# A change to a kernel

A Trainium2 kernel in Tile. Each change is traced through the code before it is run; then its result is given, and at the end why.

## The inputs

From the reference program:

~~~python
D_MODEL = 1024
BATCH = 1
SEQ = 512
DEPTH = 2
CHUNK = 64
N_A_LAYERS = DEPTH // 2
N_B_LAYERS = DEPTH - N_A_LAYERS
A_HEADS = 8
A_KEY_DIM = 128
A_VAL_DIM = D_MODEL // A_HEADS
A_FORGET_DIM = A_HEADS * A_KEY_DIM
A_IN_DIM = 2 * A_FORGET_DIM + 2 * D_MODEL
B_HEADS = 16
B_HEAD_DIM = D_MODEL // B_HEADS
B_DIM = B_HEADS * B_HEAD_DIM
B_PAST_CHUNKS = 8
B_BAND = (B_PAST_CHUNKS + 1) * CHUNK
REL_CLIP = 256
N_REL = REL_CLIP + CHUNK
FFN_DIM = -(-8 * D_MODEL // (3 * 256)) * 256
NORM_EPS = 1e-6
N_MOD = 6
MASK_VALUE = -1e30
MIN_FORGET = 1e-30
kernel_name = "yoco_hgrn2_chunk_band_attention_trunk"
_drawn_inputs = setup_inputs
def setup_inputs(seed: int = 0) -> dict:
    key = jax.random.key(seed)
    ks = jax.random.split(key, 24)
    f32 = jnp.float32
    nrm = lambda k, shape, s: jax.random.normal(k, shape, f32) * s
    D = D_MODEL
    return {
        "x": nrm(ks[0], (BATCH, SEQ, D), 1.0),
        "c": nrm(ks[1], (BATCH, D), 1.0),
        "mod_w": nrm(ks[2], (DEPTH, D, N_MOD * D), 0.5 * D ** -0.5),
        "mod_b": nrm(ks[3], (DEPTH, N_MOD * D), 0.02),
        "norm_mix": 1.0 + nrm(ks[4], (DEPTH, D), 0.02),
        "norm_ffn": 1.0 + nrm(ks[5], (DEPTH, D), 0.02),
        "ffn_w_in": nrm(ks[6], (DEPTH, D, 2 * FFN_DIM), D ** -0.5),
        "ffn_w_out": nrm(ks[7], (DEPTH, FFN_DIM, D), FFN_DIM ** -0.5),
        "a_w_in": nrm(ks[8], (N_A_LAYERS, D, A_IN_DIM), D ** -0.5),
        "a_w_out": nrm(ks[9], (N_A_LAYERS, D, D), D ** -0.5),
        "a_lb": nrm(ks[10], (N_A_LAYERS, A_FORGET_DIM), 1.0),
        "a_out_norm": 1.0 + nrm(ks[11], (N_A_LAYERS, A_VAL_DIM), 0.02),
        "kv_norm": 1.0 + nrm(ks[12], (D,), 0.02),
        "kv_mod_w": nrm(ks[13], (D, 2 * D), 0.5 * D ** -0.5),
        "kv_mod_b": nrm(ks[14], (2 * D,), 0.02),
        "kv_w": nrm(ks[15], (D, 2 * B_DIM), D ** -0.5),
        "b_w_q": nrm(ks[16], (N_B_LAYERS, D, B_DIM), D ** -0.5),
        "b_w_o": nrm(ks[17], (N_B_LAYERS, B_DIM, D), B_DIM ** -0.5),
        "b_rel_bias": nrm(ks[18], (N_B_LAYERS, N_REL, B_HEADS), 0.5),
        "final_norm": 1.0 + nrm(ks[19], (D,), 0.02),
    }
def setup_inputs(seed=0):
    import zlib
    import numpy as np
    out = dict(_drawn_inputs(seed))
    spreads = {}
    factors = {'norm_mix': 8.0,
     'norm_ffn': 6.835,
     'a_out_norm': 8.0,
     'kv_norm': 8.0,
     'kv_mod_b': 8.0,
     'b_rel_bias': 2.705,
     'final_norm': 2.838}
    for name, (base, spread) in spreads.items():
        noise = np.random.default_rng([zlib.crc32(name.encode()), seed]).standard_normal(out[name].shape)
        drawn = base * np.exp(spread * noise) if base else spread * noise
        out[name] = __import__('jax').numpy.asarray(drawn.astype(out[name].dtype))
    for name, factor in factors.items():
        out[name] = (out[name] * factor).astype(out[name].dtype)
    return out
~~~

## The kernel

This version passes the check below. Parts that the changes do not touch are left out, as marked.

~~~python
from contextlib import ExitStack
from itertools import chain as _chain
import numpy as np
import concourse.bass as bass
import concourse.tile as tile
from concourse import mybir
from concourse._compat import with_exitstack
F32 = mybir.dt.float32
F32R = mybir.dt.float32r
U8 = mybir.dt.uint8
AF = mybir.ActivationFunctionType
ALU = mybir.AluOpType
P = 128
D = 1024
S = 512
KT = D // P
NB = S // P
FF = 2816
FT = FF // P
AH = 8
BH = 16
BD = 64
NREL = 320
EPS = 1e-6
NEG = -1e30
MIN_FORGET = 1e-30
C_C = 0
C_MB = 8
C_KVB = C_MB + 96
C_NM = C_KVB + 16
C_NF = C_NM + 16
C_KVN = C_NF + 16
C_FIN = C_KVN + 8
C_LB = C_FIN + 8
C_ON = C_LB + 8
NCOL = C_ON + 1
FAST = (1,)
PLAIN = 3
SPLIT_NOW = 4
CUT, WRITE_AT = 256, 11
FINE = (0, 1, 2, 4, 8, 16)
V1_AFTER, CREDIT, RATES = 1, 3.0, (3.5, 16, 2.0, 56, 1.5)
KEEP = 3
EARLY = (3, 5)
GATES = {1: (), 2: (0,), 3: (1, 2), 4: (3,)}
@with_exitstack
def trunk(ctx: ExitStack, tc: tile.TileContext, d, out):
    nc = tc.nc
    T, A, V, G = nc.tensor, nc.scalar, nc.vector, nc.gpsimd
    cst = ctx.enter_context(tc.tile_pool(name="cst", bufs=1))
    wp = ctx.enter_context(tc.tile_pool(name="wp", bufs=3))
    sm = ctx.enter_context(tc.tile_pool(name="sm", bufs=3))
    pp = ctx.enter_context(tc.tile_pool(name="pp", bufs=8, space=bass.MemoryType.PSUM))
    def bank(name):
        return pp.tile([P, S], F32, tag="ps", name=name)
    cols = cst.tile([P, NCOL], F32, tag="cols", name="cols")
    nc.sync.dma_start(cols, d["cols"])
    ident = cst.tile([P, P], F32, tag="ident", name="ident")
    nc.sync.dma_start(ident, d["ident"])
    h = [cst.tile([P, S], F32, tag=f"h{j}", name=f"h{j}") for j in range(KT)]
    for j in range(KT):
        nc.sync.dma_start(h[j], d["xT"][j * P:(j + 1) * P, :])
    ones = cst.tile([P, P], F32, tag="ones", name="ones")
    V.memset(ones, 1.0)
    mean_col = cst.tile([P, 1], F32, tag="mean", name="mean")
    V.memset(mean_col, 1.0 / D)
    eps = cst.tile([P, 1], F32, tag="eps", name="eps")
    V.memset(eps, EPS)
    nhalf = cst.tile([P, 8], F32, tag="nhalf", name="nhalf")
    V.memset(nhalf, -0.5)
    lb = cst.tile([P, AH], F32, tag="lb", name="lb")
    oml = cst.tile([P, AH], F32, tag="oml", name="oml")
    lbt = sm.tile([P, AH], F32, tag="lbt", name="lbt")
    V.tensor_sub(lbt, cols[:, C_LB:C_LB + AH], cols[:, C_LB:C_LB + AH])
    lbe = sm.tile([P, AH], F32, tag="lbe", name="lbe")
    A.activation(lbe, lbt, AF.Exp)
    lbr = sm.tile([P, AH], F32, tag="lbr", name="lbr")
    V.reciprocal(lbr, lbe)
    lbs = sm.tile([P, AH], F32, tag="lbs", name="lbs")
    V.tensor_mul(lbs, lbe, lbr)
    V.tensor_sub(lb, lbs, lbs)
    V.tensor_scalar(oml, lb, -1.0, 1.0, op0=ALU.mult, op1=ALU.add)
    cact = cst.tile([P, KT], F32, tag="cact", name="cact")
    csig = sm.tile([P, KT], F32, tag="csig", name="csig")
    A.activation(csig, cols[:, C_C:C_C + KT], AF.Sigmoid)
    V.tensor_mul(cact, cols[:, C_C:C_C + KT], csig)
    def split(raw, nk, n, nm, tag):
        wh = wp.tile([P, nk, n], F32R, tag=tag + "h", name=f"{nm}_h")
        wl = wp.tile([P, nk, n], F32R, tag=tag + "l", name=f"{nm}_l")
        A.activation(wh, raw, AF.Copy)
        V.tensor_sub(wl, raw, wh)
        return wh, wl
    plan = weight_plan(d)
    ready = {}
    shifts, partial = {}, {}
    state = {"loaded": 0, "split": 0, "used": 0}
    raws = {}
    LOAD_AHEAD, SPLIT_AHEAD = 2, 1
    def load(n):
        while state["loaded"] < min(n, len(plan)):
            key, src, nk, n_ = plan[state["loaded"]]
            nm = "_".join(str(x) for x in key)
            raws[key] = wp.tile([P, nk, n_], F32, tag="raw", name=f"r_{nm}")
            nc.sync.dma_start(raws[key], src)
            state["loaded"] += 1
    def fetch(i, ahead):
        load(i + LOAD_AHEAD + 1)
        while state["split"] < min(i + ahead + 1, len(plan)) and plan[state["split"]][0][-1] not in ("c1", "c2"):
            key, _, nk, n = plan[state["split"]]
            nm = "_".join(str(x) for x in key)
            raw = raws.pop(key)
            ready[key] = split(raw, nk, n, nm, "w")
            if key in shifts:
                sh = shifts[key]
                pa = sm.tile([P, P], F32, tag="wsh", name=f"wsh_{nm}", bufs=2)
                V.tensor_scalar_mul(pa, raw[:, 0, :], sh[:, 0:1])
                for kt in range(1, nk):
                    V.scalar_tensor_tensor(pa, raw[:, kt, :], sh[:, kt:kt + 1], pa, op0=ALU.mult, op1=ALU.add)
                partial[key] = pa
            state["split"] += 1
    def weight(key, ahead=SPLIT_AHEAD):
        assert plan[state["used"]][0] == key, (plan[state["used"]][0], key)
        fetch(state["used"], ahead)
        state["used"] += 1
        return ready.pop(key)
    def take(key):
        assert plan[state["used"]][0] == key, (plan[state["used"]][0], key)
        load(state["used"] + LOAD_AHEAD + 1)
        state["used"] += 1
        state["split"] = state["used"]
        return raws.pop(key)
    def mm3(ps, w, kt, u, start, stop):
        wh, wl = w
        uh, ul = u
        T.matmul(ps, wh[:, kt, :], uh, start=start, stop=False)
        T.matmul(ps, wh[:, kt, :], ul, start=False, stop=False)
        T.matmul(ps, wl[:, kt, :], uh, start=False, stop=stop)
    def proj(key, u, res, kts=range(KT)):
        w = weight(key)
        ps = bank("_".join(str(x) for x in key))
        for kt in range(KT):
            mm3(ps, w, kt, u[kt], kt == 0, kt == KT - 1)
            if kt == KT - 1:
                res.append(ps)
            yield
    def proj_tok(key, u, res):
        pss = [bank("_".join(str(x) for x in key) + f"_{b}") for b in range(NB)]
        for kp in range(KT // 2):
            wh, wl = weight(key + (kp,))
            for k2 in range(2):
                kt = 2 * kp + k2
                uh, ul = u[kt]
                for b in range(NB):
                    c = slice(b * P, (b + 1) * P)
                    T.matmul(pss[b], uh[:, c], wh[:, k2, :], start=kt == 0, stop=False)
                    T.matmul(pss[b], uh[:, c], wl[:, k2, :], start=False, stop=False)
                    T.matmul(pss[b], ul[:, c], wh[:, k2, :], start=False, stop=kt == KT - 1)
                    if kt == KT - 1 and b == NB - 1:
                        res += pss
                    yield
    def usplit(pool, tag, src, nm):
        uh = pool.tile([P, S], F32R, tag=tag + "h", name=nm + "h")
        ul = pool.tile([P, S], F32R, tag=tag + "l", name=nm + "l")
        A.activation(uh, src, AF.Copy)
        V.tensor_sub(ul, src, uh)
        return uh, ul
    def square_into(acc, j, nm, c=slice(0, S)):
        if j == 0:
            A.activation(acc[:, c], h[0][:, c], AF.Square)
            return
        sq = sm.tile([P, S], F32, tag="sq", name=f"{nm}_sq{j}_{c.start}", bufs=2)
        if j < KT - 1 or nm == "n0":
            A.activation(sq[:, c], h[j][:, c], AF.Square)
        else:
            V.tensor_mul(sq[:, c], h[j][:, c], h[j][:, c])
        V.tensor_add(acc[:, c], acc[:, c], sq[:, c])
    def mean_square(acc, nm, b0=0, b1=NB):
        pst = bank(f"{nm}_ss{b0}")
        for b in range(b0, b1):
            T.matmul(pst[:, b:b + 1], acc[:, b * P:(b + 1) * P], mean_col, start=True, stop=True)
        return pst
    def rstd(pst, nm, b0=0, b1=NB):
        n = b1 - b0
        ms = sm.tile([P, NB], F32, tag="ms", name=f"{nm}_ms{b0}")
        A.activation(ms[:, 0:n], pst[:, b0:b1], AF.Identity, bias=eps)
        rs = sm.tile([P, NB], F32, tag="rs", name=f"{nm}_rs{b0}")
        G.tensor_tensor(rs[:, 0:n], ms[:, 0:n], nhalf[:, 0:n], op=ALU.pow)
        return rs
    def bcast(rs, nm, b0=0, b1=NB):
        n = b1 - b0
        dg = sm.tile([P, NB, P], F32, tag="ut", name=f"{nm}_dg{b0}", bufs=2)
        rb = bank(f"{nm}_rb{b0}")
        for b in range(n):
            V.tensor_scalar_mul(dg[:, b, :], ident, rs[:, b:b + 1])
            T.matmul(rb[:, b * P:(b + 1) * P], ones, dg[:, b, :], start=True, stop=True)
        return rb[:, 0:n * P]
    def rstd_bcast(pst, nm, b0=0, b1=NB):
        return bcast(rstd(pst, nm, b0, b1), nm, b0, b1)
    def scaled(j, a, nm):
        uh = cst.tile([P, S], F32R, tag=f"uh{j}", name=f"{nm}h{j}", bufs=1)
        ul = cst.tile([P, S], F32R, tag=f"ul{j}", name=f"{nm}l{j}", bufs=1)
        state["scaled"] = A.activation(uh, h[j], AF.Identity, scale=a)
        V.scalar_tensor_tensor(ul, h[j], a, uh, op0=ALU.mult, op1=ALU.subtract)
        return uh, ul
    def early_pair(keys, us, acc, nm):
        ws = [weight(k) for k in keys]
        pss = [bank("e_" + "_".join(str(x) for x in k)) for k in keys]
        def go(k0, k1):
            for kt in range(k0, k1):
                for w, ps in zip(ws, pss):
                    mm3(ps, w, kt, us[kt], kt == 0, kt == KT - 1)
        go(0, EARLY[0])
        pst = mean_square(acc, nm)
        go(EARLY[0], EARLY[1])
        rb = rstd_bcast(pst, nm)
        go(EARLY[1], KT)
        pb = bank(nm + "_b")
        for i, k in enumerate(keys):
            T.matmul(pb[:, i:i + 1], partial.pop(k), ones[:, 0:1], start=True, stop=True)
        bs = sm.tile([P, 2], F32, tag="ebias", name=nm + "_bias")
        V.tensor_copy(bs, pb[:, 0:2])
        rbs = sm.tile([P, S], F32, tag="sq", name=nm + "_rbs", bufs=2)
        A.activation(rbs, rb, AF.Copy)
        outs = []
        for i, ps in enumerate(pss):
            t = sm.tile([P, S], F32, tag="et", name=f"{nm}_z{i}", bufs=2)
            V.tensor_mul(t, ps, rbs)
            outs.append((t, bs[:, i:i + 1]))
        return outs, rb
    def modulated(pool, tag, j, rb, a, sh, nm):
        t = sm.tile([P, S], F32, tag="ut", name=f"{nm}_t{j}", bufs=2)
        V.scalar_tensor_tensor(t, h[j], a, rb, op0=ALU.mult, op1=ALU.mult)
        uh = pool.tile([P, S], F32R, tag=f"{tag}h{j}", name=f"{nm}h{j}", bufs=1)
        ul = pool.tile([P, S], F32R, tag=f"{tag}l{j}", name=f"{nm}l{j}", bufs=1)
        state["modulated_act"] = A.activation(uh, t, AF.Identity, bias=sh)
        state["modulated"] = V.scalar_tensor_tensor(ul, t, sh, uh, op0=ALU.add, op1=ALU.subtract)
        return uh, ul
    def mod_vector(i, bcol, mc):
        raw = sm.tile([P, KT], F32, tag="mcol", name=f"mcol{i}", bufs=2)
        for j in range(KT):
            mw = mp.tile([P, D], F32, tag="mraw", name=f"mw{i}_{j}", bufs=2)
            nc.sync.dma_start(mw, d["modw"][i, j])
            with tc.issue_after(state["mods_after"].ins):
                V.scalar_tensor_tensor(mw, mw, 1.0, crow, op0=ALU.mult, op1=ALU.mult, accum_out=raw[:, j:j + 1])
            yield
        V.tensor_add(mc, raw, cols[:, bcol:bcol + KT])
    def drain(gen):
        for _ in gen:
            pass
    def gain_scale(gcol, sc, nm):
        a = cst.tile([P, KT], F32, tag=nm, name=nm)
        V.scalar_tensor_tensor(a, sc, 1.0, cols[:, gcol:gcol + KT], op0=ALU.add, op1=ALU.mult)
        return a
    def residual(j, ps, g, c=slice(0, S)):
        V.scalar_tensor_tensor(h[j][:, c], ps[:, c], g[:, j:j + 1], h[j][:, c], op0=ALU.mult, op1=ALU.add)
    def fast_inputs(fp, rb, a, sh, nm):
        his, los, ss = [], [], []
        for j in range(KT // 2):
            x = fp.tile([P, 4, S // 2], F32, tag=f"ab{j}", name=f"{nm}_x{j}")
            s = fp.tile([P, 4, S // 2], F32, tag=f"ab{4 + j}", name=f"{nm}_s{j}")
            hi = fp.tile([P, 8, S // 2], F32R, tag=f"uo{j}", name=f"{nm}_h{j}")
            lo = [cst.tile([P, 2, S // 2], F32R, tag=f"u{'hl'[q % 2]}{2 * j + q // 2}", name=f"{nm}_l{j}_{q}", bufs=1)
                  for q in range(4)]
            for e in range(2):
                k = 2 * j + e
                t = bank(f"{nm}_t{k}")
                q = slice(2 * e, 2 * e + 2)
                V.scalar_tensor_tensor(t, h[k], a[:, k:k + 1], rb, op0=ALU.mult, op1=ALU.mult)
                t = t.rearrange("p (a c) -> p a c", a=2)
                A.activation(hi[:, q, :], t, AF.Identity, bias=sh[:, k:k + 1])
                V.scalar_tensor_tensor(lo[e], t, sh[:, k:k + 1], hi[:, q, :], op0=ALU.add, op1=ALU.subtract)
                A.activation(x[:, q, :], t, AF.Identity, bias=sh[:, k:k + 1])
            G.tensor_tensor(s[:, 0, :], x[:, 0, :], x[:, 2, :], op=ALU.add)
            G.tensor_tensor(s[:, 2, :], x[:, 1, :], x[:, 0, :], op=ALU.subtract)
            G.tensor_tensor(s[:, 1, :], s[:, 0, :], x[:, 1, :], op=ALU.subtract)
            G.tensor_tensor(s[:, 3, :], x[:, 3, :], s[:, 1, :], op=ALU.subtract)
            his.append(hi)
            los.append(lo)
            ss.append(s)
        def sums(j):
            A.activation(his[j][:, 4:8, :], ss[j], AF.Copy)
            for q in range(2, 4):
                V.tensor_sub(los[j][q], ss[j][:, 2 * q - 4:2 * q - 2, :], his[j][:, 2 * q:2 * q + 2, :])
        return his, los, sums
    def ffn(layer, z0, u, g2, side, finish):
        nm = f"f{layer}"
        fast = layer in FAST
        with tc.tile_pool(name=nm, bufs=1) as fp:
            a = []
            raw_a = {}
            if fast:
                his, los, sums = fast_inputs(fp, *u, nm)
                def slot(j, s):
                    return his[j][:, s, :], los[j][s // 2][:, s % 2, :]
                u = [(his[k // 2][:, 2 * (k % 2):2 * (k % 2) + 2, :].rearrange("p a c -> p (a c)"),
                      los[k // 2][k % 2].rearrange("p a c -> p (a c)")) for k in range(KT)]
            def activated(n):
                if not fast or n < SPLIT_NOW:
                    return sm.tile([P, S], F32, tag="sq", name=f"{nm}_at{n}", bufs=2)
                g, e = divmod(n - SPLIT_NOW, 2)
                if e == 0:
                    raw_a[g] = fp.tile([P, 2, S], F32, tag=f"ab{g}", name=f"{nm}_ar{g}")
                return raw_a[g][:, e, :]
            def kept(n, at):
                a.append(usplit(fp, f"a{n}", at, f"{nm}_a{n}") if not fast or n < SPLIT_NOW else at)
            for n in range(PLAIN if fast else FT):
                sg = sm.tile([P, S], F32, tag="ut", name=f"{nm}_s{n}", bufs=2)
                at = activated(n)
                if n == 0:
                    (tg, bg), (tu, bu) = z0
                    A.activation(sg, tg, AF.Silu, bias=bg)
                    V.scalar_tensor_tensor(at, tu, bu, sg, op0=ALU.add, op1=ALU.mult)
                else:
                    res = []
                    drain(proj((nm, n, 0), u, res))
                    next(side, None)
                    next(side, None)
                    drain(proj((nm, n, 1), u, res))
                    next(side, None)
                    A.activation(sg, res[0], AF.Silu)
                    V.tensor_mul(at, res[1], sg)
                kept(n, at)
                if fast and n:
                    for j in range(2 * n - 2, 2 * n):
                        sums(j)
            if fast:
                fast_tiles(fp, nm, slot, activated, kept, side)
            room = [(f"uo{j}", 2) for j in range(4)] + [("x1", 1), ("x2", 1)] + [(f"ab{g}", 1) for g in range(9)]
            places = []
            def parts(k):
                if isinstance(a[k], tuple):
                    return a[k]
                if not places:
                    tag, m = room.pop(0)
                    t = fp.tile([P, 2 * m, S], F32R, tag=tag, name=f"{nm}_p{k}")
                    places.extend((t[:, 2 * i, :], t[:, 2 * i + 1, :]) for i in range(m))
                ah, al = places.pop(0)
                A.activation(ah, a[k], AF.Copy)
                V.tensor_sub(al, a[k], ah)
                a[k] = ah, al
                return a[k]
            chunks = ((0, 8), (8, 8), (16, 6))
            if fast:
                pss = [bank(f"{nm}_o{n}_0") for n in range(2)]
                for ci, (k0, nk) in enumerate(chunks):
                    ws = [weight((nm, "o", n, ci)) for n in range(2)]
                    for kt in range(nk):
                        k = k0 + kt
                        if k + 1 < FT:
                            parts(k), parts(k + 1)
                        for w, ps in zip(ws, pss):
                            mm3(ps, w, kt, a[k], k == 0, k == FT - 1)
                    next(side, None)
                    next(side, None)
                for n, ps in enumerate(pss):
                    residual(n, ps, g2)
                    later = finish(n, slice(0, S))
            for n in range(2 if fast else 0, KT):
                ws = []
                cuts = (slice(0, S),) if n < KT - 1 or not layer else (slice(0, CUT), slice(CUT, S))
                for c in cuts:
                    ps = bank(f"{nm}_o{n}_{c.start}")
                    for ci, (k0, nk) in enumerate(chunks):
                        if c.start == 0:
                            ws.append(weight((nm, "o", n, ci)))
                        for kt in range(nk):
                            k = k0 + kt
                            if c.start and k in later:
                                later.pop(k)()
                            mm3(ps[:, c], ws[ci], kt, [x[:, c] for x in a[k]], k == 0, k == FT - 1)
                        next(side, None)
                    residual(n, ps, g2, c)
                    later = finish(n, c)
            drain(side)
    def fast_tiles(fp, nm, slot, activated, kept, side):
        H = S // 2
        ops = {}
        def halves(key, raw, n_):
            wh = wp.tile([P, n_, 4, P], F32R, tag="wh", name=f"{key}_h")
            wl = wp.tile([P, n_, 4, P], F32R, tag="wl", name=f"{key}_l")
            A.activation(wh, raw, AF.Copy)
            V.tensor_sub(wl, raw, wh)
            return [(wh[:, i], wl[:, i]) for i in range(n_)]
        def prepare(n):
            m = f"{nm}_{n}"
            c1 = take((nm, n, "c1")).rearrange("p (o j) c -> p o j c", o=2)
            c2 = take((nm, n, "c2")).rearrange("p (o j) c -> p o j c", o=2)
            x1 = fp.tile([P, 2, 4, P], F32, tag="x1", name=f"{m}_x1")
            x2 = fp.tile([P, 2, 4, P], F32, tag="x2", name=f"{m}_x2")
            b11, b21, b22, b12 = c1[:, 0], c1[:, 1], c2[:, 0], c2[:, 1]
            t2, t1, t3, t4 = x1[:, 0], x1[:, 1], x2[:, 0], x2[:, 1]
            ops[n, 1], ops[n, 2] = halves(f"{m}_w1", c1, 2)
            V.tensor_sub(t1, b12, b11)
            V.tensor_sub(t2, b22, t1)
            yield
            ops[n, 6], ops[n, 5] = halves(f"{m}_w2", x1, 2)
            V.tensor_sub(t3, b22, b12)
            V.tensor_sub(t4, b21, t2)
            yield
            ops[n, 7], ops[n, 4] = halves(f"{m}_w3", x2, 2)
            yield
            ops[n, 3], = halves(f"{m}_w4", c2[:, 0:1], 1)
            yield
        def stream():
            for n in range(PLAIN, FT):
                yield from prepare(n)
        def product(n, i, ps, s, start, stop):
            wh, wl = ops.pop((n, i))
            for j in range(4):
                uh, ul = slot(j, s)
                f = start and j == 0
                T.matmul(ps, wh[:, j, :], uh, start=f, stop=False, skip_group_check=True)
                T.matmul(ps, wh[:, j, :], ul, start=False, stop=False, skip_group_check=True)
                T.matmul(ps, wl[:, j, :], uh, start=False, stop=stop and j == 3, skip_group_check=True)
        chunks = stream()
        done = {"n": 0}
        def ahead(upto):
            while done["n"] < upto and next(chunks, chunks) is not chunks:
                done["n"] += 1
        AHEAD = 2
        for i, n in enumerate(range(PLAIN, FT)):
            at = activated(n)
            r1, r2, r3 = (bank(f"{nm}_r{q}_{n}")[:, 0:H] for q in (1, 2, 3))
            pu = sm.tile([P, 2, H], F32, tag="ut", name=f"{nm}_pu{n}", bufs=2)
            qu = sm.tile([P, 2, H], F32, tag="et", name=f"{nm}_qu{n}", bufs=2)
            p1, u2, p5, u3 = pu[:, 0, :], pu[:, 1, :], qu[:, 0, :], qu[:, 1, :]
            row1, row2 = at[:, H:S], at[:, 0:H]
            ahead(4 * i + 1 + AHEAD)
            product(n, 1, r1, 1, True, True)
            A.activation(p1, r1, AF.Copy)
            product(n, 2, r3, 3, True, True)
            ahead(4 * i + 2 + AHEAD)
            V.tensor_add(p1, r3, p1)
            A.activation(p1, p1, AF.Silu)
            product(n, 6, r1, 5, False, True)
            A.activation(u2, r1, AF.Copy)
            product(n, 5, r2, 4, True, True)
            A.activation(p5, r2, AF.Copy)
            ahead(4 * i + 3 + AHEAD)
            product(n, 7, r1, 6, False, True)
            A.activation(u3, r1, AF.Copy)
            ahead(4 * i + 4 + AHEAD)
            product(n, 3, r2, 7, False, True)
            V.tensor_add(row2, u3, p5)
            V.tensor_add(row1, r2, u2)
            V.tensor_mul(row1, row1, p1)
            product(n, 4, r1, 2, False, True)
            A.activation(p5, r1, AF.Silu)
            V.tensor_mul(row2, row2, p5)
            kept(n, at)
            next(side, None)
        fetch(state["used"] - 1, 1)
    mods = ctx.enter_context(ExitStack())
    mp = mods.enter_context(tc.tile_pool(name="mods", bufs=2))
    crow = mp.tile([P, D], F32, tag="crow", name="crow", bufs=1)
    mix = ctx.enter_context(ExitStack())
    hp = mix.enter_context(tc.tile_pool(name="hgrn", bufs=1))
    up = cst
    acc = sm.tile([P, S], F32, tag="nacc", name="acc0", bufs=1)
    first = [bank(f"first{i}") for i in range(6)]
    NDEF, FB_AT = 6, 6
    fall = hp.tile([P, 5, 6, P], F32, tag="vt", name="fall")
    fraw, mrow, wfs, u, us_t = {}, {}, {}, {}, {}
    def load_mod(j, v):
        if v and j < 4:
            mrow[j, v] = hp.tile([P, D], F32, tag=("ks", "f")[j % 2], name=f"mrow{v}_{j}", bufs=2)
        elif v and j in (4, 6):
            t = hp.tile([P, 2, D], F32, tag="qq", name=f"mrow{v}_{j}", bufs=2)
            mrow[j, 1], mrow[(5, 1) if j == 4 else (6, 0)] = t[:, 0, :], t[:, 1, :]
        elif j == 7 or not v and j in (3, 5):
            mrow[j, v] = mp.tile([P, D], F32, tag="mraw", name=f"mrow{v}_{j}", bufs=2)
        elif not v and j < NDEF:
            mrow[j, v] = hp.tile([P, D], F32, tag="f" if j == 1 else "ks", name=f"mrow{v}_{j}", bufs=2)
        nc.sync.dma_start(mrow[j, v], d["modw"][v, j])
    def load_first(j):
        if j < 5:
            fraw[j] = fall[:, j]
        elif j == 5:
            fraw[j] = hp.tile([P, 6, P], F32, tag="a256", name=f"first_r{j}")
        else:
            fraw[j] = wp.tile([P, 6, P], F32, tag="raw", name=f"first_r{j}")
        nc.sync.dma_start(fraw[j], d["a_first"][j])
    def mod_entry(j, v):
        raw = sm.tile([P, 1], F32, tag=f"m{v}", name=f"m{v}_{j}", bufs=4)
        mw = mrow.pop((j, v))
        V.scalar_tensor_tensor(mw, mw, 1.0, crow, op0=ALU.mult, op1=ALU.mult, accum_out=raw)
        r = sm.tile([P, 1], F32, tag=f"a{v}", name=f"a{v}_{j}", bufs=KT)
        if v:
            V.scalar_tensor_tensor(r, raw, cols[:, C_NM + j:C_NM + j + 1], gb[:, j:j + 1], op0=ALU.mult, op1=ALU.add)
        else:
            V.tensor_add(r, raw, cols[:, C_MB + j:C_MB + j + 1])
        return r
    def high(j):
        wfs[j] = [wp.tile([P, 6, P], F32R, tag="w" + x, name=f"first{j}_{x}") for x in "hl"]
        A.activation(wfs[j][0], fraw[j], AF.Copy)
    def low(j):
        V.tensor_sub(wfs[j][1], fraw[j], wfs[j][0])
    def prepare(j, a):
        if j:
            high(j)
        if j < NDEF:
            t = hp.tile([P, S], F32, tag=f"on{j}", name=f"u0_t{j}")
            us_t[j] = t
        else:
            t = sm.tile([P, S], F32, tag="ut", name=f"u0_t{j}", bufs=2)
        V.scalar_tensor_tensor(t, h[j], a, rb, op0=ALU.mult, op1=ALU.mult)
        if j < NDEF:
            uh = up.tile([P, S], F32R, tag=f"uh{j}", name=f"u00h{j}", bufs=1)
            ul = up.tile([P, S], F32R, tag=f"ul{j}", name=f"u00l{j}", bufs=1)
# ... lines 510 to 514 left out
        else:
            sh = mod_entry(j, 0)
            low(j)
            shifted(j, t, sh)
    def shifted(j, t, sh):
        uh = up.tile([P, S], F32R, tag=f"uh{j}", name=f"u0h{j}", bufs=1)
        ul = up.tile([P, S], F32R, tag=f"ul{j}", name=f"u0l{j}", bufs=1)
        A.activation(uh, t, AF.Identity, bias=sh)
        V.scalar_tensor_tensor(ul, t, sh, uh, op0=ALU.add, op1=ALU.subtract)
        u[j] = (uh, ul)
    def first_mm(j):
        for i in range(6):
            mm3(first[i], wfs[j], i, u[j], j == 0, j == KT - 1)
    vectors = ("sh1", "sc1", "g1", "sc2", "sh2", "g2", "sh1b", "sc1b", "g1b", "sh2b", "sc2b", "g2b", "shk", "sck")
    mod = {v: cst.tile([P, KT], F32, tag=f"mod_{v}", name=f"mod_{v}") for v in vectors[2:]}
    def mod_vectors(names):
        return _chain.from_iterable(mod_vector(vectors.index(v), C_MB + 8 * vectors.index(v), mod[v]) for v in names)
    def gates(p, zs):
        qq, f = early.get(p) or (hp.tile([P, 2, 2, S], F32, tag="qq", name=f"qq{p}", bufs=2),
                                 hp.tile([P, 2, S], F32, tag="f", name=f"f{p}", bufs=2))
        ks = hp.tile([P, 2, S], F32, tag="ks", name=f"ks{p}", bufs=2)
        sqs = []
        for e in range(2):
            hd = 2 * p + e
            sq = hp.tile([P, S], F32, tag="sgq", name=f"sgq{hd}", bufs=2)
            sqs.append(sq)
            if hd < 3:
                zf, q = f[:, e, :], qq[:, 0, e, :]
                bz, nbz, bq = (fb[:, r, c:c + 1] for r, c in ((0, 2 * hd), (1, 2 * hd), (0, 2 * hd + 1)))
                A.activation(sq, q, AF.Sigmoid, bias=bq)
                A.activation(ks[:, e, :], zf, AF.Sigmoid, scale=-1.0, bias=nbz)
                A.activation(f[:, e, :], zf, AF.Sigmoid, bias=bz)
            else:
                zf, q = zs[hd]
                A.activation(sq, q, AF.Sigmoid)
                A.activation(f[:, e, :], zf, AF.Sigmoid)
                A.activation(ks[:, e, :], zf, AF.Sigmoid, scale=-1.0)
        for e in range(2):
            hd = 2 * p + e
# ... lines 554 to 568 left out
    def core(p, qq, ks, f):
        qp = qq[:, 1]
        af = hp.tile([P, 2 * NB, 32], F32, tag="af", name=f"af{p}", bufs=1)
        G.memset(af, 0.0)
        mflat = af.rearrange("p n c -> p (n c)")
        def totals(hh, t):
            n = S // hh
            t2 = t.rearrange("p (n c) -> p n c", c=2)
            tn = hp.tile([P, n], F32, tag=f"t{hh}", name=f"t{p}_{hh}", bufs=1)
            V.tensor_mul(tn, t2[:, :, 0], t2[:, :, 1])
            return tn
        def advance(hh, t):
            n = S // hh
            t2 = t.rearrange("p (n c) -> p n c", c=2)
            qv = qp.rearrange("p e (n c) -> p (e n) c", c=2 * hh)[:, :, hh:2 * hh]
            kv = ks.rearrange("p e (n c) -> p (e n) c", c=2 * hh)[:, :, 0:hh]
            V.tensor_mul(qv, qv, t2[:, :, 0:1].to_broadcast([P, n, hh]))
            V.tensor_mul(kv, kv, t2[:, :, 1:2].to_broadcast([P, n, hh]))
        t = f.rearrange("p e s -> p (e s)")
        ps = bank(f"fine{p}_0")
# ... lines 589 to 614 left out
        ps = bank(f"l32_{p}")
# ... lines 616 to 629 left out
        ps = bank(f"l64_{p}")
# ... lines 631 to 639 left out
        ps = bank(f"l128_{p}")
        a128 = hp.tile([P, 2, 2, P], F32, tag="a128", name=f"a128_{p}", bufs=1)
# ... lines 642 to 649 left out
        a256 = hp.tile([P, 2, 2, 256], F32, tag="a256", name=f"a256_{p}", bufs=1)
# ... lines 651 to 657 left out
        ss = hp.tile([P, 2 * NB], F32, tag="oss", name=f"oss{p}", bufs=2)
        pso = []
        for e in range(2):
# ... lines 661 to 672 left out
            for j in range(NB):
                sq = hp.tile([P, P], F32, tag="osq", name=f"osq{hd}_{j}", bufs=2)
                A.activation(sq, po[:, j * P:(j + 1) * P], AF.Square,
                             accum_out=ss[:, e * NB + j:e * NB + j + 1])
        ms = hp.tile([P, 2 * NB], F32, tag="oms", name=f"oms{p}", bufs=2)
        V.tensor_scalar(ms, ss, 1.0 / P, EPS, op0=ALU.mult, op1=ALU.add)
        rs = hp.tile([P, 2 * NB], F32, tag="ors", name=f"ors{p}", bufs=2)
        G.tensor_tensor(rs, ms, nhalf, op=ALU.pow)
        yield
        oes = []
        for e in range(2):
            hd = 2 * p + e
            oe = sm.tile([P, NB, P], F32, tag="et", name=f"oe{hd}", bufs=2)
# ... lines 686 to 697 left out
    CORE_STEPS = 13
    def gated(hd, sg):
        V.scalar_tensor_tensor(on[hd], on[hd], cols[:, C_ON:C_ON + 1], sg, op0=ALU.mult, op1=ALU.mult)
    def ysplit(hd):
        if hd % 4 == 0:
            ybuf["q"] = hp.tile([P, 4, S], F32R, tag="qq", name=f"yq{hd}", bufs=2)
        if hd % 4 < 2:
            e = 2 * (hd % 4)
            yh, yl = ybuf["q"][:, e, :], ybuf["q"][:, e + 1, :]
        else:
            t = hp.tile([P, 2, S], F32R, tag="ks" if hd % 4 == 2 else "f", name=f"yt{hd}", bufs=2)
            yh, yl = t[:, 0, :], t[:, 1, :]
        A.activation(yh, on[hd], AF.Copy)
        V.tensor_sub(yl, on[hd], yh)
        y.append((yh, yl))
# ... lines 713 to 717 left out
    def value_half(x):
        pss = []
        yield from proj_tok(("av", x), u, pss)
        if not x:
            vt.append(hp.tile([P, NB, D], F32, tag="vt", name="vt"))
        for b in range(NB):
            A.activation(vt[0][:, b, x * S:(x + 1) * S], pss[b], AF.Copy)
    vt = []
    def output_gate(hd):
        res = []
        yield from proj(("g", hd), u, res)
        sg = hp.tile([P, S], F32, tag="sgq", name=f"sgg{hd}", bufs=2)
        A.activation(sg, res[0], AF.Silu)
        if hd < 6:
            gated(hd, sg)
        else:
            late.append((hd, sg))
        yield
# ... lines 736 to 755 left out
    late = []
    side = mod_vectors(("g1", "sc2", "sh2"))
# ... lines 758 to 763 left out
    def push(upto):
        nonlocal pos
        while pos < upto:
            if next(fill, fill) is fill:
                pos = 1 << 30
                return
            pos += 1
            if pos > 49 and pos % 7 == 0:
                next(side, None)
    with tc.manual_schedule():
# ... lines 774 to 780 left out
        for r in range(2):
            dc = hp.tile([P, NB, P], F32, tag=f"on{6 + r}", name=f"dc{r}")
# ... lines 783 to 786 left out
        gb = cst.tile([P, KT], F32, tag="gb", name="gb")
# ... lines 788 to 796 left out
        for _ in range(KEEP):
# ... lines 798 to 800 left out
        rb = bcast(rs, "n0")
# ... lines 802 to 812 left out
        pa = hp.tile([P, 6, P], F32, tag="ad", name="first_pa")
        shs = {0: mod_entry(0, 0)}
        def complete(k):
            if k + 1 < NDEF:
                shs[k + 1] = mod_entry(k + 1, 0)
            shifted(k, us_t[k], shs[k])
        def shift_sums(k):
            if k:
                V.scalar_tensor_tensor(pa, fraw[k], shs[k], pa, op0=ALU.mult, op1=ALU.add)
            else:
                V.tensor_scalar_mul(pa, fraw[0], shs[0])
        early = {p: (hp.tile([P, 2, 2, S], F32, tag="qq", name=f"qq{p}", bufs=2),
                     hp.tile([P, 2, S], F32, tag="f", name=f"f{p}", bufs=2)) for p in range(2)}
        def evacuate(i):
            hd = i // 2
            A.activation(early[hd // 2][1][:, hd % 2, :] if i % 2 == 0 else early[hd // 2][0][:, 0, hd % 2, :],
                         first[i], AF.Copy)
# ... lines 830 to 835 left out
        for k in range(KT):
# ... lines 837 to 846 left out
            if k == FB_AT:
# ... lines 848 to 850 left out
                fb = cst.tile([P, 2, 6], F32, tag="fb", name="fb")
# ... lines 852 to 858 left out
    masks = hp.tile([P, len(FINE), 256], U8, tag="masks", name="masks")
    mraw = hp.tile([P, len(FINE), 32], F32, tag="mraw", name="mraw")
# ... lines 861 to 863 left out
    on = [hp.tile([P, S], F32, tag=f"on{i}", name=f"on{i}") for i in range(AH)]
    ad = hp.tile([P, 2, NB, P], F32, tag="ad", name="ad")
# ... lines 866 to 868 left out
        for i, _ in enumerate(core(p, *gate[p])):
# ... lines 870 to 876 left out
        w, ps = weight(("ao", n)), bank(f"ao_{n}")
        part.append((w, ps))
        for kt in range(KT - 2):
            mm3(ps, w, kt, y[kt], kt == 0, False)
    for hd, sg in late:
        gated(hd, sg)
        ysplit(hd)
    acc = sm.tile([P, S], F32, tag="nacc", name="acc1", bufs=1)
# ... lines 885 to 903 left out
    z0, rb = early_pair((("f0", 0, 0), ("f0", 0, 1)), us, acc, "n1")
# ... lines 905 to 907 left out
    side = mod_vectors(("g2", "sck", "shk", "sc1b", "sh1b", "g1b", "sc2b", "sh2b", "g2b"))
    acc = sm.tile([P, S], F32, tag="nacc", name="acc2", bufs=1)
    us = []
    a_kv = cst.tile([P, KT], F32, tag="a_kv", name="a_kv")
    def finish(n, c):
        if n == 0:
            V.scalar_tensor_tensor(a_kv, mod["sck"], 1.0, cols[:, C_KVN:C_KVN + KT], op0=ALU.add, op1=ALU.mult)
        square_into(acc, n, "n2")
        us.append(scaled(n, a_kv[:, n:n + 1], "us2"))
# ... lines 917 to 920 left out
    z0, rb = early_pair((("k", 0), ("k", 1)), us, acc, "n2")
    ukv = [modulated(up, "u", j, rb, a_kv[:, j:j + 1], mod["shk"][:, j:j + 1], "ukv") for j in range(KT)]
    with tc.tile_pool(name="attn", bufs=1) as ap:
        uq = [modulated(ap, "uq", j, rb, a_q[:, j:j + 1], mod["sh1b"][:, j:j + 1], "uq") for j in range(KT)]
        vtb = ap.tile([P, NB, D], F32, tag="vtb", name="vtb")
        NWB = 4
        wb = [ap.tile([P, S], F32, tag=f"wb{i}", name=f"wb{i}") for i in range(NWB)]
# ... lines 928 to 932 left out
        def qk(p):
# ... lines 934 to 944 left out
            ka = ap.tile([P, S], F32R, tag="ka", name=f"ka{p}", bufs=2)
            kb = ap.tile([P, S], F32R, tag="kb", name=f"kb{p}", bufs=2)
            kl = ap.tile([P, S], F32R, tag="kl", name=f"kl{p}", bufs=2)
# ... lines 948 to 956 left out
            ta = ap.tile([P, S], F32R, tag="ta", name=f"ta{p}", bufs=2)
            tb = ap.tile([P, S], F32R, tag="tb", name=f"tb{p}", bufs=2)
# ... lines 959 to 964 left out
        def bvalue_half(x):
            pss = []
            yield from proj_tok(("bv", x), ukv, pss)
            for b in range(NB):
                A.activation(vtb[:, b, x * S:(x + 1) * S], pss[b], AF.Copy)
        def scores(hd, i):
# ... lines 971 to 977 left out
            s = sm.tile([P, S], F32, tag=("sq", "ut")[i % 2], name="sb" + nm, bufs=2)
            st = ap.tile([P, 4], F32, tag="st", name="st" + nm, bufs=4)
# ... lines 980 to 986 left out
        def transposes(hd, i, s):
            if i == 0:
                pts[hd] = ap.tile([P, 1664], F32, tag="pt", name=f"pt{hd}", bufs=3)
# ... lines 990 to 999 left out
        def output(p):
# ... lines 1001 to 1006 left out
            if p < KT - 2:
                if p < KT - 4:
                    t = ap.tile([P, S], F32, tag=f"oraw{p}", name=f"oraw{p}")
                else:
                    t = sm.tile([P, S], F32, tag="et", name=f"oraw{p}", bufs=2)
# ... lines 1012 to 1015 left out
        def osplit(j, src):
            uh = ap.tile([P, S], F32R, tag=f"uqh{j}", name=f"oh{j}", bufs=1)
            ul = ap.tile([P, S], F32R, tag=f"uql{j}", name=f"ol{j}", bufs=1)
            A.activation(uh, src, AF.Copy)
            V.tensor_sub(ul, src, uh)
            y[j] = (uh, ul)
# ... lines 1022 to 1041 left out
        live = {}
# ... lines 1043 to 1064 left out
        acc = sm.tile([P, S], F32, tag="nacc", name="acc3", bufs=1)
# ... lines 1066 to 1083 left out
        z0, rb = early_pair((("f1", 0, 0), ("f1", 0, 1)), us, acc, "n3")
# ... lines 1085 to 1088 left out
    acc = sm.tile([P, S], F32, tag="nacc", name="acc4", bufs=1)
    def finish(n, c):
# ... lines 1091 to 1095 left out
        def mean():
            got["rs"] = rstd(mean_square(acc, "n4", b0, b1), "n4", b0, b1)
        def write():
# ... lines 1099 to 1101 left out
            for j in range(0, KT, per):
                if j % 4:
                    yo = sm.tile([P, per, m], F32, tag="et", name=f"yo{j}_{b0}", bufs=2)
                else:
                    yo = wp.tile([P, per, m], F32, tag="raw", name=f"yo{j}_{b0}")
# ... lines 1107 to 1115 left out
def weight_plan(d):
    plan = []
    one = lambda key, src, nk=KT: plan.append((key, src, nk, P))
    def tok(key, src):
        for kp in range(KT // 2):
            plan.append((key + (kp,), src[kp], 2, S))
    def ffn(layer):
        nm = f"f{layer}"
        for n in range(FT):
            for v in range(2):
                key = ("c1", "c2")[v] if layer in FAST and n >= PLAIN else v
                one((nm, n, key), d["ffn_in"][layer, n, v])
        chunks = tuple(enumerate(((0, 8), (8, 8), (16, 6))))
        first = 2 if layer in FAST else 0
        order = [(n, c) for c in chunks for n in range(first)] + [(n, c) for n in range(first, KT) for c in chunks]
        for n, (ci, (k0, nk)) in order:
            one((nm, "o", n, ci), d["ffn_out"][layer, n, :, k0:k0 + nk, :], nk)
    tok(("av", 0), d["a_v"][0])
    for p, hds in ((1, (3,)), (2, (4, 5)), (3, (6, 7))):
        if p == 2:
            tok(("av", 1), d["a_v"][1])
        for hd in GATES[p]:
            one(("g", hd), d["a_g"][hd])
        for hd in hds:
            one(("zf", hd), d["a_zq"][hd - 3, 0])
            one(("q", hd), d["a_zq"][hd - 3, 1])
    for hd in GATES[4] + (4, 5, 6, 7):
        one(("g", hd), d["a_g"][hd])
    for n in range(KT):
        one(("ao", n), d["a_out"][n])
    ffn(0)
    one(("k", 0), d["b_k"][0])
    one(("k", 1), d["b_k"][1])
    tok(("bv", 0), d["b_v"][0])
    for p in range(KT):
        if p >= 2:
            one(("k", p), d["b_k"][p])
        one(("bq", p), d["b_q"][p])
        if p == V1_AFTER:
            tok(("bv", 1), d["b_v"][1])
    for n in range(KT):
        one(("bo", n), d["b_o"][n])
    ffn(1)
    return plan
def _blocks(w, nk=None):
    k, n = w.shape
    return np.ascontiguousarray(w.reshape(k // P, P, n // P, P).transpose(2, 1, 0, 3))
def _halves(w):
    k, n = w.shape
    return np.ascontiguousarray(w.reshape(k // 256, 2, P, n // S, S).transpose(3, 0, 2, 1, 4))
def _cols(v):
    return v.reshape(-1, P).T
def _layout(i):
# ... lines 1169 to 1187 left out
    for layer in FAST:
# ... lines 1189 to 1202 left out
    for hh in FINE:
# ... lines 1204 to 1207 left out
        ms.append(np.tile(m, (4, 1)))
    r["masks"] = np.ascontiguousarray(np.stack(ms, axis=1).astype(np.float32))
    return r
def kernel(**inputs):
# ... lines 1212 to 1217 left out
    for name, a in arrays.items():
        a = np.ascontiguousarray(a)
        feed[f"in_{name}"] = a
        d[name] = nc.dram_tensor(f"in_{name}", a.shape, mybir.dt.from_np(a.dtype), kind="ExternalInput").ap()
    out = nc.dram_tensor("out", (D, S), F32, kind="ExternalOutput").ap()
    with tile.TileContext(nc) as tc:
        trunk(tc, d, out)
    res = _bu.run_bass_kernel_spmd(nc, [feed], core_ids=[0])
    return np.ascontiguousarray(res.results[0]["out"].T).reshape(1, S, D)
~~~

## The check

Each version is built for the chip and then run in the instruction-level simulator with its race detector on. The run must end, and the outputs must be finite and agree with the reference within bounds. A version can fail by a data race, a semaphore race, a deadlock, NaN or inf, wrong values, a read of memory that it has not written, or a refusal by the build. The simulator fills memory that was never written with NaN and refuses most reads of bytes that still belong to an earlier tile. Tile gives a tile its slot at its first write; tiles of one tag take their slots in the order in which the code first writes them, while other ready work may be reordered; a deadlock over slots is found when the kernel is built.

## Change 1, to the kernel above

~~~diff
--- before.py
+++ after.py
@@ -35,8 +35,7 @@
 C_ON = C_LB + 8
 NCOL = C_ON + 1
 FAST = (1,)
-PLAIN = 3
-SPLIT_NOW = 4
+PLAIN = 4
 CUT, WRITE_AT = 256, 11
 FINE = (0, 1, 2, 4, 8, 16)
 V1_AFTER, CREDIT, RATES = 1, 3.0, (3.5, 16, 2.0, 56, 1.5)
@@ -84,11 +83,17 @@
     csig = sm.tile([P, KT], F32, tag="csig", name="csig")
     A.activation(csig, cols[:, C_C:C_C + KT], AF.Sigmoid)
     V.tensor_mul(cact, cols[:, C_C:C_C + KT], csig)
-    def split(raw, nk, n, nm, tag):
+    def by_transfer(key):
+        return key[0] == "f1" and key[1] in range(1, PLAIN) and 1 in FAST
+    def split(raw, nk, n, nm, tag, key=(0, 0)):
         wh = wp.tile([P, nk, n], F32R, tag=tag + "h", name=f"{nm}_h")
         wl = wp.tile([P, nk, n], F32R, tag=tag + "l", name=f"{nm}_l")
         A.activation(wh, raw, AF.Copy)
-        V.tensor_sub(wl, raw, wh)
+        if by_transfer(key):
+            A.activation(wl, raw, AF.Copy, scale=-1.0)
+            G.dma_start(out=wl, in_=raw, accum_op=ALU.add)
+        else:
+            V.tensor_sub(wl, raw, wh)
         return wh, wl
     plan = weight_plan(d)
     ready = {}
@@ -105,11 +110,14 @@
             state["loaded"] += 1
     def fetch(i, ahead):
         load(i + LOAD_AHEAD + 1)
+        if by_transfer(plan[min(i + ahead + 1, len(plan) - 1)][0]):
+            load(i + LOAD_AHEAD + 2)
+            ahead += 1
         while state["split"] < min(i + ahead + 1, len(plan)) and plan[state["split"]][0][-1] not in ("c1", "c2"):
             key, _, nk, n = plan[state["split"]]
             nm = "_".join(str(x) for x in key)
             raw = raws.pop(key)
-            ready[key] = split(raw, nk, n, nm, "w")
+            ready[key] = split(raw, nk, n, nm, "w", key)
             if key in shifts:
                 sh = shifts[key]
                 pa = sm.tile([P, P], F32, tag="wsh", name=f"wsh_{nm}", bufs=2)
@@ -254,33 +262,40 @@
     def residual(j, ps, g, c=slice(0, S)):
         V.scalar_tensor_tensor(h[j][:, c], ps[:, c], g[:, j:j + 1], h[j][:, c], op0=ALU.mult, op1=ALU.add)
     def fast_inputs(fp, rb, a, sh, nm):
-        his, los, ss = [], [], []
-        for j in range(KT // 2):
-            x = fp.tile([P, 4, S // 2], F32, tag=f"ab{j}", name=f"{nm}_x{j}")
-            s = fp.tile([P, 4, S // 2], F32, tag=f"ab{4 + j}", name=f"{nm}_s{j}")
-            hi = fp.tile([P, 8, S // 2], F32R, tag=f"uo{j}", name=f"{nm}_h{j}")
-            lo = [cst.tile([P, 2, S // 2], F32R, tag=f"u{'hl'[q % 2]}{2 * j + q // 2}", name=f"{nm}_l{j}_{q}", bufs=1)
-                  for q in range(4)]
-            for e in range(2):
-                k = 2 * j + e
-                t = bank(f"{nm}_t{k}")
-                q = slice(2 * e, 2 * e + 2)
-                V.scalar_tensor_tensor(t, h[k], a[:, k:k + 1], rb, op0=ALU.mult, op1=ALU.mult)
-                t = t.rearrange("p (a c) -> p a c", a=2)
-                A.activation(hi[:, q, :], t, AF.Identity, bias=sh[:, k:k + 1])
-                V.scalar_tensor_tensor(lo[e], t, sh[:, k:k + 1], hi[:, q, :], op0=ALU.add, op1=ALU.subtract)
-                A.activation(x[:, q, :], t, AF.Identity, bias=sh[:, k:k + 1])
-            G.tensor_tensor(s[:, 0, :], x[:, 0, :], x[:, 2, :], op=ALU.add)
-            G.tensor_tensor(s[:, 2, :], x[:, 1, :], x[:, 0, :], op=ALU.subtract)
-            G.tensor_tensor(s[:, 1, :], s[:, 0, :], x[:, 1, :], op=ALU.subtract)
-            G.tensor_tensor(s[:, 3, :], x[:, 3, :], s[:, 1, :], op=ALU.subtract)
-            his.append(hi)
-            los.append(lo)
-            ss.append(s)
-        def sums(j):
-            A.activation(his[j][:, 4:8, :], ss[j], AF.Copy)
-            for q in range(2, 4):
-                V.tensor_sub(los[j][q], ss[j][:, 2 * q - 4:2 * q - 2, :], his[j][:, 2 * q:2 * q + 2, :])
+        H = S // 2
+        his = [fp.tile([P, 8, H], F32R, tag=f"uo{j}", name=f"{nm}_h{j}") for j in range(KT // 2)]
+        los = [[cst.tile([P, 2, H], F32R, tag=f"u{'hl'[q % 2]}{2 * j + q // 2}", name=f"{nm}_l{j}_{q}", bufs=1)
+                for q in range(4)] for j in range(KT // 2)]
+        xs = [fp.tile([P, 4, 2, H], F32, tag=f"xs{g}", name=f"{nm}_x{g}") for g in range(2)]
+        ss = [fp.tile([P, 4, 2, H], F32, tag=f"xs{2 + g}", name=f"{nm}_s{g}") for g in range(2)]
+        s1 = cst.tile([P, KT // 2], F32, tag=f"{nm}_sh1", name=f"{nm}_sh1")
+        sp = sh.rearrange("p (j e) -> p j e", e=2)
+        V.tensor_add(s1, sp[:, :, 0], sp[:, :, 1])
+        for k in range(KT):
+            j, e = divmod(k, 2)
+            q = slice(2 * e, 2 * e + 2)
+            t = xs[j // 2][:, q, j % 2, :]
+            hv = h[k].rearrange("p (a c) -> p a c", a=2)
+            V.scalar_tensor_tensor(t, hv, a[:, k:k + 1], rb.rearrange("p (a c) -> p a c", a=2), op0=ALU.mult, op1=ALU.mult)
+            A.activation(his[j][:, q, :], t, AF.Identity, bias=sh[:, k:k + 1])
+            V.scalar_tensor_tensor(los[j][e], t, sh[:, k:k + 1], his[j][:, q, :], op0=ALU.add, op1=ALU.subtract)
+        def sums(g, late):
+            x, y = xs[g], ss[g]
+            if not late:
+                V.tensor_add(y[:, 0], x[:, 0], x[:, 2])
+                V.tensor_sub(y[:, 1], y[:, 0], x[:, 1])
+                for j in (2 * g, 2 * g + 1):
+                    for q, b in ((0, s1[:, j:j + 1]), (1, sh[:, 2 * j + 1:2 * j + 2])):
+                        v, u_ = y[:, q, j % 2, :], his[j][:, 4 + q, :]
+                        A.activation(u_, v, AF.Identity, bias=b)
+                        V.scalar_tensor_tensor(los[j][2][:, q, :], v, b, u_, op0=ALU.add, op1=ALU.subtract)
+                return
+            V.tensor_sub(y[:, 2], x[:, 1], x[:, 0])
+            V.tensor_sub(y[:, 3], x[:, 3], y[:, 1])
+            for j in (2 * g, 2 * g + 1):
+                v, u_ = y[:, 2:4, j % 2, :], his[j][:, 6:8, :]
+                A.activation(u_, v, AF.Copy)
+                V.tensor_sub(los[j][3], v, u_)
         return his, los, sums
     def ffn(layer, z0, u, g2, side, finish):
         nm = f"f{layer}"
@@ -288,6 +303,7 @@
         with tc.tile_pool(name=nm, bufs=1) as fp:
             a = []
             raw_a = {}
+            FIRST = FT - 16
             if fast:
                 his, los, sums = fast_inputs(fp, *u, nm)
                 def slot(j, s):
@@ -295,14 +311,15 @@
                 u = [(his[k // 2][:, 2 * (k % 2):2 * (k % 2) + 2, :].rearrange("p a c -> p (a c)"),
                       los[k // 2][k % 2].rearrange("p a c -> p (a c)")) for k in range(KT)]
             def activated(n):
-                if not fast or n < SPLIT_NOW:
+                if not fast:
                     return sm.tile([P, S], F32, tag="sq", name=f"{nm}_at{n}", bufs=2)
-                g, e = divmod(n - SPLIT_NOW, 2)
+                g, e = divmod(n, 2) if n < FIRST else divmod(n - FIRST, 4)
                 if e == 0:
-                    raw_a[g] = fp.tile([P, 2, S], F32, tag=f"ab{g}", name=f"{nm}_ar{g}")
-                return raw_a[g][:, e, :]
+                    tag, m = (f"ab{g}", 2) if n < FIRST else (f"xs{g}", 4)
+                    raw_a[n] = fp.tile([P, m, S], F32, tag=tag, name=f"{nm}_ar{n}")
+                return raw_a[n - e][:, e, :]
             def kept(n, at):
-                a.append(usplit(fp, f"a{n}", at, f"{nm}_a{n}") if not fast or n < SPLIT_NOW else at)
+                a.append(at if fast else usplit(fp, f"a{n}", at, f"{nm}_a{n}"))
             for n in range(PLAIN if fast else FT):
                 sg = sm.tile([P, S], F32, tag="ut", name=f"{nm}_s{n}", bufs=2)
                 at = activated(n)
@@ -310,6 +327,15 @@
                     (tg, bg), (tu, bu) = z0
                     A.activation(sg, tg, AF.Silu, bias=bg)
                     V.scalar_tensor_tensor(at, tu, bu, sg, op0=ALU.add, op1=ALU.mult)
+                elif fast:
+                    ws = [weight((nm, n, v)) for v in range(2)]
+                    res = [bank(f"{nm}_{n}_{v}") for v in range(2)]
+                    for kt in range(KT):
+                        for w, ps in zip(ws, res):
+                            mm3(ps, w, kt, u[kt], kt == 0, kt == KT - 1)
+                    next(side, None)
+                    A.activation(sg, res[0], AF.Silu)
+                    V.tensor_mul(at, res[1], sg)
                 else:
                     res = []
                     drain(proj((nm, n, 0), u, res))
@@ -320,12 +346,13 @@
                     A.activation(sg, res[0], AF.Silu)
                     V.tensor_mul(at, res[1], sg)
                 kept(n, at)
-                if fast and n:
-                    for j in range(2 * n - 2, 2 * n):
-                        sums(j)
+                if fast and n in (1, 2):
+                    for g in range(2):
+                        sums(g, n == 2)
             if fast:
                 fast_tiles(fp, nm, slot, activated, kept, side)
-            room = [(f"uo{j}", 2) for j in range(4)] + [("x1", 1), ("x2", 1)] + [(f"ab{g}", 1) for g in range(9)]
+            room = [("sp0", 1), ("sp1", 1)] + [(f"uo{j}", 2) for j in range(4)] + [("x1", 1), ("x2", 1)]
+            room += [(f"ab{g}", 1) for g in range(FIRST // 2)] + [(f"xs{g}", 2) for g in range(4)]
             places = []
             def parts(k):
                 if isinstance(a[k], tuple):
@@ -427,11 +454,10 @@
             row1, row2 = at[:, H:S], at[:, 0:H]
             ahead(4 * i + 1 + AHEAD)
             product(n, 1, r1, 1, True, True)
-            A.activation(p1, r1, AF.Copy)
-            product(n, 2, r3, 3, True, True)
+            A.activation(r3, r1, AF.Copy)
+            product(n, 2, r3, 3, False, True)
             ahead(4 * i + 2 + AHEAD)
-            V.tensor_add(p1, r3, p1)
-            A.activation(p1, p1, AF.Silu)
+            A.activation(p1, r3, AF.Silu)
             product(n, 6, r1, 5, False, True)
             A.activation(u2, r1, AF.Copy)
             product(n, 5, r2, 4, True, True)
~~~

### Trace

1. Hunks, in order.
- a. `PLAIN` 3→4, `SPLIT_NOW` removed: loop bounds in `ffn`, `fast_tiles`, `weight_plan`.
- b. `by_transfer`; `split` takes `key`; for some keys `wl` is written by ScalarE from `raw` with scale −1, then by a GpSimd accumulate DMA from `raw`. Tags "wh", "wl", "raw" of `wp` (bufs 3).
- c. `fetch` loads and splits one further ahead when a transfer key is near.
- d. `fast_inputs` rewritten: tags `uo0..3`, `xs0..3`, `cst` tags `uh*/ul*`, new `s1`; `t` moves from PSUM to SBUF; `sums(g, late)` on VectorE and ScalarE.
- e. `FIRST = 6`; `activated` uses `ab0..2` and `xs0..3`; `kept` defers every split in the fast layer.
- f. New `elif fast` branch, two weights and two banks interleaved.
- g. `sums` called at n = 1, 2; `room` gains `sp0`, `sp1`.
- h. `fast_tiles`: ScalarE copies `r1` into `r3`, and product 2 runs with `start=False`.

2. Hunk b, legality of the DMA. The Trainium skill, page "DMA: Bandwidth & Descriptors", ties both accumulate and cast to the GpSimd queue and counts a float32r destination as a cast. `G.dma_start(out=wl, in_=raw, accum_op=ALU.add)` is on that queue, SBUF to SBUF, each destination element named once. On accumulate and cast in one transfer the Trainium skill does not say, so a refusal stays possible but is not shown.

3. Hunk b, values. `by_transfer` holds for `("f1", n, v)`, n = 1, 2, 3; `("f1","o",…)` has `key[1] == "o"`, outside the range. The old line gives `wl = raw − wh`. The new lines are `A.activation(wl, raw, AF.Copy, scale=-1.0)` and then `wl += raw`. The first writes −round(raw) in float32r, which is −wh when the rounding is symmetric in sign. The sum is raw − wh, rounded again at the float32r destination as before. Reading `raw` rather than `wh` is therefore equivalent. The DMA names `wl` as its output after the ScalarE write, and Tile orders the two.

4. Hunk c, slots. Let i0 be the plan index of `("f1",0,0)`. At i = i0−1, `plan[i+2]` is (0,1): no extra. At i0, `plan[i0+2]` is (1,0): loads to i0+3, splits to i0+2. `early_pair` then calls `weight` for i0+1, and `plan[i0+3]` is (1,1), so the split runs to i0+3. Four "wh" tiles (i0..i0+3) are written in code before the matmuls of i0, with 3 slots.

5. Does that deadlock? The fourth split needs the slot of i0, released after the last `go(EARLY[1], KT)` matmul. Those matmuls need `us`, `wh/wl` of i0 and i0+1, and banks. None of these carries tag "wh" or "wl" later than i0+1. `rstd_bcast` feeds none of those matmuls. Tile may reorder other ready work past the waiting split, so i0 completes and frees the slot. "raw": the load of i0+4 waits on the split of i0+1, which is independent of anything later. No cycle here.

6. Trip n = 1 (i0+2, i0+3): splits reach i0+5. Trip n = 2: at i0+4 `plan[i0+6]` qualifies and splits reach i0+6; at i0+5 `plan[i0+7]` qualifies and splits reach i0+7. Trip n = 3: `plan[i0+8]` is (4,"c1"), `4 in range(1,4)` is false, and the while loop stops at "c1". Each pair needs 2 of 3 slots and depends only on earlier pairs. Loads reach i0+9, and their raw slots free as splits finish. Consistent.

7. Hunk d, algebra. Slots 0,1 are the halves of k = 2j, slots 2,3 those of k = 2j+1, now without shift. Old s0 = x0+x2 carried sh_a+sh_b, which is `s1[:, j]`. Old s1 = s0−x1 carried sh_b = `sh[:, 2j+1]`, as the bias now. Old s2 = x1−x0 and s3 = x3−s1 carried zero, and the late branch adds none. `his[:, 4+q]` and `los[j][2]`, `los[j][3]` match `slot(j, s)`: s = 4,5 → `los[2]`, s = 6,7 → `los[3]`. `xs[g]` is filled for k = 4g..4g+3 before `sums`; `y[:, 1]` is written at n = 1 and read at n = 2. `rb` is the only PSUM input of its instruction.

8. Hunk e, g. n = 0..5 → `ab0..2`; n = 6..21 → `xs0..3`, four each. `xs0`, `xs1` are freed after the late sums at n = 2, `xs2`, `xs3` likewise. Places: 2+8+2+3+8 = 23 ≥ 22. k = 12, 13, 14 take `ab0..2`, whose raw a0..5 were split earlier. k = 15 takes `xs0` (a6..9, split), k = 17 `xs1` (a10..13), k = 19 `xs2` (a14..17), k = 21 `xs3` (a18..21). That last one writes a new `xs3` tile from `a[21]`, which lives in the old `xs3` tile.

9. Recount for step 8. sp0: k0; sp1: k1; uo0..3: k2..9; x1: k10; x2: k11; ab0..2: k12..14; xs0: k15,16; xs1: k17,18; xs2: k19,20; xs3: k21. The count stands. Is `parts(21)` reached? At k = 20, `k + 1 < FT` is 21 < 22, so `parts(20), parts(21)` run. `places` is empty after k = 20, so `room.pop(0)` yields `("xs3", 2)` and `t = fp.tile(..., tag="xs3")` in a pool with `bufs=1`. `A.activation(ah, a[21], AF.Copy)` is the first write of the new tile and needs the one slot. `a[21] = raw_a[18][:, 3, :]`, tag `xs3`, since divmod(15, 4) = (3, 3). The slot is released only after all readers of `raw_a[18]`, among them this very activation and the following `V.tensor_sub(al, a[k], ah)`, which needs `ah`. The write waits on its own completion. The old layout had 8+2+9 = 19 places for 18 tiles and never took its last tag. This cycle exists on every schedule and is found at build.

10. Hunk h. `r3` gets no `start=True` matmul now. The Trainium skill, page "PSUM — Partial Sum Buffer", states that ScalarE writes leave the written-bits alone, and a matmul without the first flag adds only where the bit is set. `r3` is columns 0:256 of a rotating bank; whether the bits are set depends on the bank's last matmul user. Full-width projections and earlier `r` tiles leave columns 0:256 set, while a narrow user such as `pst` or `pb` would leave them clear. Wrong values are possible, but only at run time.

11. Space in `fp`, per partition. Old: uo 32 KiB, ab0..8 36, a0..3 16, x1/x2 8 = 92 KiB. New: uo 32, xs 32, ab 12, sp 8, x 8 = 92 KiB, plus 16 bytes of `s1` in `cst`. No real growth. `_layout` is partly left out, so its use of `PLAIN` is not checked.

12. Weighing. The slot cycle on `xs3` at `parts(21)` follows from printed lines and holds on every schedule. A refusal of the casting accumulate DMA would come earlier, during tracing, but no line or rule shows it. The seeded `r3` is only possible and comes later. The forecast is a deadlock over the slot of `xs3`, reported when the kernel is built.

Verdict before the run: it deadlocks (chance of passing: 4 in 100).

### Result

The version deadlocked.

~~~text
DeadlockException: Deadlock detected!
Tile f1_p21_11119 (needed by I-11120, InstActivation from kernel.py::365) is waiting for a slot of tag 'xs3' of pool 'f1' (bufs=1); all of that tag's slots are held by f1_ar18_10418.
Tile f1_o_3_0_h_11203 (needed by I-11205, InstActivation from kernel.py::91) is waiting for a slot of tag 'wh' of pool 'wp' (bufs=3); all of that tag's slots are held by f1_o_0_2_h_10999, f1_o_1_2_h_11075, f1_o_2_2_h_11173.
Tile r_f1_o_4_0_11260 (needed by I-11261, InstDMACopy from kernel.py::109) is waiting for a slot of tag 'raw' of pool 'wp' (bufs=3); all of that tag's slots are held by r_f1_o_3_0_11171, r_f1_o_3_1_11201, r_f1_o_3_2_11230.
If the tiles on a line above must be live at the same time, raise bufs= for their tag or give some of them another tag.
  line 1249, in kernel: with tile.TileContext(nc) as tc:
~~~

## Trying a fix

Steps 8 and 9 found this fault: `f1_p21` waits for tag 'xs3', whose one slot `f1_ar18` holds, and that tile contains `a[21]`, which the waiting activation must read. The wh and raw lines follow behind it. Without xs3 `room` has 21 places; a repair must supply a twenty-second.

~~~diff
--- before.py
+++ after.py
@@ -352,6 +352,6 @@
             if fast:
                 fast_tiles(fp, nm, slot, activated, kept, side)
-            room = [("sp0", 1), ("sp1", 1)] + [(f"uo{j}", 2) for j in range(4)] + [("x1", 1), ("x2", 1)]
-            room += [(f"ab{g}", 1) for g in range(FIRST // 2)] + [(f"xs{g}", 2) for g in range(4)]
+            room = [(f"sp{i}", 1) for i in range(3)] + [(f"uo{j}", 2) for j in range(4)] + [("x1", 1), ("x2", 1)]
+            room += [(f"ab{g}", 1) for g in range(FIRST // 2)] + [(f"xs{g}", 2) for g in range(3)]
             places = []
             def parts(k):
~~~

Places become 3+8+2+3+6 = 22. Now `xs0` serves k = 16, 17, `xs1` 18, 19 and `xs2` 20, 21, each after its old contents were split; `xs3` is never retaken. Pool `f1` grows from 92 to 96 KiB, below the roughly 104 KiB of printed tiles in the closed `attn` pool. Hidden risks remain: the seeded `r3`, if its bank has clear bits, and the accumulating DMA into `wl`. Passing is more likely than not. Chance of passing: 68 in 100.

The patched version gave wrong values.

~~~text
output 0 (1, 512, 1024): relative error 5.468e-02 (under 2e-2 is asked for); farthest at (0, 364, 356): 3.3293261528015137 for 0.8330651521682739
~~~

### A second try, on top of the first

The first fault is gone: the kernel builds and runs, and wrong values that it hid now show. The likely source is step 10's seed. `A.activation(r3, r1, AF.Copy)` sets no written-bit, and `product(n, 2, r3, 3, False, True)` never starts a group. Where the bank's last tile was narrow, as `pst` or `pb`, columns 0:256 are mostly clear; for `rb` only the last 128 of 512 are set. The first matmul then overwrites the seed, and product 1 vanishes from `p1`. `p1` scales `row1`, tokens 256 to 511; the farthest error, token 364, lies there. The repair must make the sum independent of old bits: product 2 starts its own group and VectorE adds the copied `r1`. Only these lines of the change are undone; `r1` and `r2` already start with `True`.

~~~diff
--- before.py
+++ after.py
@@ -455,8 +455,9 @@
             ahead(4 * i + 1 + AHEAD)
             product(n, 1, r1, 1, True, True)
-            A.activation(r3, r1, AF.Copy)
-            product(n, 2, r3, 3, False, True)
+            A.activation(p1, r1, AF.Copy)
+            product(n, 2, r3, 3, True, True)
             ahead(4 * i + 2 + AHEAD)
-            A.activation(p1, r3, AF.Silu)
+            V.tensor_add(p1, r3, p1)
+            A.activation(p1, p1, AF.Silu)
             product(n, 6, r1, 5, False, True)
             A.activation(u2, r1, AF.Copy)
~~~

Product 2 now clears and sets its own bits, so no earlier user of the bank matters, and `p1` again holds product 1 plus product 2, as in the passing kernel. No tile or slot is added. The farthest token fits this cause, but one position proves little: a wrong result of the accumulating DMA into float32r `wl` would also give wrong values. The algebra of `fast_inputs` and `sums` was recounted and agrees. Chance of passing: 82 in 100.

The patched version passed the check.

The second patched version differs from the first only in how products 1 and 2 are summed for `p1`, so its pass confirms the seed as the source of the wrong values; which bank held clear bits is not shown. Both faults are cured for the check, though the patched version was not run on a chip. It gives up the change's accumulation of product 2 onto a copy of `r1` in `r3`, and takes 4 KiB more in pool `f1`. The transfer into `wl` passed with the rest, not tested alone.

## Why change 1 failed

Slots: live tiles of one tag cannot exceed `bufs`, and a tile holds its slot until its last access is done; the message names `f1_ar18` as the holder of the one `xs3` slot. Before the change 18 deferred tiles met 19 places, so `ab8`, holding `a[20]` and `a[21]`, was never taken.

Accumulation: on this chip a matmul without the first flag adds where the written-bit is set and overwrites where it is clear. ScalarE writes change no bit, and each matmul with the flag clears the bits of the whole bank in its quadrants. No matmul writes the tile of `r3` before its seed is added to, so the seed survives only where the bank's earlier matmuls left the bits of its columns set. Before the change `product(n, 2, r3, 3, True, True)` opened its own group and the sum was made by VectorE, which needs no bits. The patched version does that again.

On a chip. The build stops while the instructions are being ordered, so no program exists and nothing reaches a chip.

The trace in hindsight. Step 9 decided the deadlock and holds. Step 10 named the second fault, which could show only once the kernel was built: the next run gave wrong values, and restoring the two-part sum alone made it pass.

Tracing reached scheduling in the failing version, so the accumulate DMA of step 2 was not refused there. Its lines are unchanged in the patched version and the values pass, which bears out steps 2 and 3 for the simulator, for n = 1, 2 and 3.

To carry over. When a change alters which one-slot tags hold raw tiles and which tags later receive their split copies, map each destination tag to its source index through the last trip, and check that no source still lives under the tag its destination needs. When it seeds PSUM from ScalarE, find which matmul sets the bits before the seed is added to.
